# A change to a kernel

A Trainium2 kernel in raw Bass. Each change is traced through the code before it is run; then its result is given, and at the end why.

## The inputs

From the reference program:

~~~python
D_MODEL = 1024
BATCH = 1
SEQ = 512
DEPTH = 2
CTX_LEN = 256
GRID_W = 64
N_POOL_GROUPS = 4
POOL_GROUP = 128
POOL_WIDTH = N_POOL_GROUPS * POOL_GROUP
POOL_WINDOWS = (2, 4, 8, 16)
GLA_HEADS = 4
GLA_DK = 64
GLA_DV = 128
GLA_KW = GLA_HEADS * GLA_DK
GLA_VW = GLA_HEADS * GLA_DV
GATE_RANK = 16
GATE_TAU = 16.0
CHUNK = 64
D_FF = 2816
N_MOD = 9
EPS = 1e-6
OFF_K = 0
OFF_V = OFF_K + GLA_KW
OFF_AF = OFF_V + GLA_VW
OFF_AB = OFF_AF + GATE_RANK
OFF_Q = OFF_AB + GATE_RANK
OFF_R = OFF_Q + GLA_KW
OFF_POOL = OFF_R + GLA_VW
OFF_GP = OFF_POOL + POOL_WIDTH
OFF_GG = OFF_GP + D_MODEL
IN_COLS = OFF_GG + D_MODEL
kernel_name = "hybrid_pool_gla_macaron_dit"
_drawn_inputs = setup_inputs
def setup_inputs(seed: int = 0) -> dict:
    key = jax.random.key(seed)
    ks = jax.random.split(key, 24)
    f32 = jnp.float32
    L = DEPTH
    def nrm(k, shape, fan):
        return jax.random.normal(k, shape, f32) * (fan ** -0.5)
    def near_one(k, shape):
        return 1.0 + 0.02 * jax.random.normal(k, shape, f32)
    def small(k, shape, s):
        return s * jax.random.normal(k, shape, f32)
    return {
        "x": jax.random.normal(ks[0], (BATCH, SEQ, D_MODEL), f32),
        "c": jax.random.normal(ks[1], (BATCH, D_MODEL), f32),
        "ctx": jax.random.normal(ks[2], (BATCH, CTX_LEN, D_MODEL), f32),
        "c_ctx": jax.random.normal(ks[3], (D_MODEL,), f32),
        "w_mod": nrm(ks[4], (L, D_MODEL, N_MOD * D_MODEL), D_MODEL),
        "b_mod": small(ks[5], (L, N_MOD * D_MODEL), 0.02),
        "norm_w": near_one(ks[6], (L, 3, D_MODEL)),
        "ffn1_up": nrm(ks[7], (L, D_MODEL, 2 * D_FF), D_MODEL),
        "ffn1_down": nrm(ks[8], (L, D_FF, D_MODEL), D_FF),
        "w_in": nrm(ks[9], (L, D_MODEL, IN_COLS), D_MODEL),
        "w_af_up": nrm(ks[10], (L, GATE_RANK, GLA_KW), GATE_RANK),
        "b_af": small(ks[11], (L, GLA_KW), 0.1),
        "w_ab_up": nrm(ks[12], (L, GATE_RANK, GLA_KW), GATE_RANK),
        "b_ab": small(ks[13], (L, GLA_KW), 0.1),
        "gla_norm_w": near_one(ks[14], (L, GLA_DV)),
        "pool_w": nrm(ks[15], (L, N_POOL_GROUPS, POOL_GROUP, POOL_GROUP), POOL_GROUP),
        "pool_scale": near_one(ks[16], (L, POOL_WIDTH)),
        "w_br_pool": nrm(ks[17], (L, POOL_WIDTH, D_MODEL), POOL_WIDTH),
        "w_br_gla": nrm(ks[18], (L, GLA_VW, D_MODEL), GLA_VW),
        "w_out": nrm(ks[19], (L, D_MODEL, D_MODEL), D_MODEL),
        "ffn2_up": nrm(ks[20], (L, D_MODEL, 2 * D_FF), D_MODEL),
        "ffn2_down": nrm(ks[21], (L, D_FF, D_MODEL), D_FF),
        "final_norm_w": near_one(ks[22], (D_MODEL,)),
    }
def setup_inputs(seed=0):
    import zlib
    import numpy as np
    out = dict(_drawn_inputs(seed))
    spreads = {}
    factors = {'b_af': 3.124, 'b_ab': 3.597, 'gla_norm_w': 8.0, 'pool_scale': 6.014, 'final_norm_w': 2.82}
    for name, (base, spread) in spreads.items():
        noise = np.random.default_rng([zlib.crc32(name.encode()), seed]).standard_normal(out[name].shape)
        drawn = base * np.exp(spread * noise) if base else spread * noise
        out[name] = __import__('jax').numpy.asarray(drawn.astype(out[name].dtype))
    for name, factor in factors.items():
        out[name] = (out[name] * factor).astype(out[name].dtype)
    return out
~~~

## The kernel

This version passes the check below. Parts that the changes do not touch are left out, as marked.

~~~python
from contextlib import ExitStack
import numpy as np
import concourse.bass as bass
from concourse import mybir
P = 128
D = 1024
SEQ = 512
CTX = 256
NT = SEQ + CTX
DEPTH = 2
GRID_W = 64
GRID_H = SEQ // GRID_W
# ... lines 13 to 20 left out
CHUNK = 64
# ... lines 22 to 33 left out
DC = D // P
# ... lines 35 to 37 left out
MODC = N_MOD * DC
MODJ = MODC // 2
START_JOBS = 2 * DC // 2
# ... lines 41 to 48 stand in the diff
BLK = 32
JOB_COLS = 2 * 2 * P // BLK
# ... lines 51 to 57 left out
ds = bass.ds
# ... lines 59 to 66 left out
BOTH = ((0, SEQ), (SEQ, CTX))
LATENT = ((0, SEQ),)
LATENT_HALVES = ((0, SEQ // 2), (SEQ // 2, SEQ // 2))
def groups_of(layer, ffn):
    return QUARTERS if (layer, ffn) in FAST else THIRDS
def make_plan():
    plan, unit, pair, job, fast_pairs = [], 0, 0, START_JOBS, 0
    def add(kind, layer, pairs, ffn=0, third=0, jobs=0, units=None, parts=BOTH, ahead=None, fast=False):
        nonlocal unit, pair, job, fast_pairs
        units = 2 * pairs if units is None else units
        plan.append(dict(kind=kind, layer=layer, ffn=ffn, third=third, unit=unit, pair=pair, parts=parts, ahead=ahead,
                         pairs=pairs, units=units, job=job if plan else job - 2, jobs=jobs, fast=fast, first_fast=fast_pairs))
        unit, pair, job = unit + units, pair + pairs, job + jobs
        fast_pairs += pairs if fast else 0
    def add_ffn(layer, ffn, jobs):
        end = layer == DEPTH - 1 and ffn == 1
        parts = LATENT if end else BOTH
        groups = groups_of(layer, ffn)
        for t, (_, n) in enumerate(groups):
            add("up", layer, n, ffn, t, jobs[2 * t], parts=parts,
# ... lines 87 to 112 stand in the diff
    return [two("k", OFF_K, 0), [("a", OFF_AF, 2 * RANK, 0)], two("q", OFF_Q, 0), two("v", OFF_V, 0), two("v", OFF_V, 1)]
def fill_units():
# ... lines 115 to 117 left out
FILL = 8
SLOTS = 12
# ... lines 120 to 125 stand in the diff
KEND_ORDER = ((0, 1), (1, 1), (0, 0), (1, 0))
FWD = [*range(SEQ // CHUNK, NCH), *range(SEQ // CHUNK)]
# ... lines 128 to 130 left out
def gla_slot(l, kind, pr=0, i=0):
# ... lines 132 to 144 left out
def parts_of(kind, layer, what=None):
    if layer == DEPTH - 1 and (kind in ("gates", "out") or what in ("q", "r", "u")):
        return LATENT
    return BOTH
def phase_parts(ph):
    return ph["parts"]
def build(nc, t):
    plan = make_plan()
# ... lines 153 to 160 left out
    wraw = sb("wraw", [P, 4, DC, P])
# ... lines 162 to 172 left out
    cond = sb("cond", [P, 2 * DC])
    eps = sb("eps", [P, 1])
    fold = sb("fold", [P, BLK])
    tok = sb("tok", [P, HEADS * NBLK])
    class Layout:
        def __init__(self):
            self.stack, self.n = ExitStack(), 0
        def __call__(self, name, shape, dt=F32):
            return self.stack.enter_context(nc.sbuf_tensor(name, shape, dt))
        def skip(self, kib, name):
            return self(name, [P, kib * 256])
        def done(self):
            self.stack.close()
    lay = Layout()
# ... lines 187 to 195 left out
    lay = Layout()
# ... lines 197 to 204 left out
    lay = Layout()
# ... lines 206 to 208 left out
    lay = Layout()
# ... lines 210 to 216 left out
    lay = Layout()
    lay.skip(129, "pad_mod")
    modraw = lay("modraw", [P, 2, DC // 2, 2 * P])
    macc = lay("macc", [P, 2, 2 * P])
# ... lines 221 to 226 stand in the diff
    whi_more = lay("whi_more", [P, 2, DC, P], F32R)
    wlo_more = lay("wlo_more", [P, 2, DC, P], F32R)
    lay.done()
    lay = Layout()
# ... lines 231 to 242 left out
    lay = Layout()
# ... lines 244 to 246 left out
    lay = Layout()
# ... lines 248 to 250 left out
    lay = Layout()
# ... lines 252 to 266 left out
    lay = Layout()
# ... lines 268 to 278 left out
    lay = Layout()
# ... lines 280 to 284 left out
    lay = Layout()
# ... lines 286 to 288 left out
    lay = Layout()
# ... lines 290 to 295 left out
    def bank(b, c0=0, n=512):
        return ps[:, 512 * b + c0:512 * b + c0 + n]
# ... lines 298 to 304 left out
    w_used = sem("w_used")
# ... lines 306 to 308 left out
    m_ready = sem("m_ready")
# ... lines 310 to 320 left out
    mod_loaded = [sem(f"mod_loaded{i}") for i in range(2)]
# ... lines 322 to 326 left out
    mod_step = sem("mod_step")
    mod_sum = sem("mod_sum")
    mod_turned = sem("mod_turned")
    mod_reduced = sem("mod_reduced")
# ... lines 331 to 408 left out
    pool_step = sem("pool_step")
    dve_step = sem("dve_step")
    act_step = sem("act_step")
    def repeat(eng, start, end, first, body):
        if first and start < end:
            body(start)
            start += 1
        if end - start == 1:
            body(start)
        elif end > start:
            with eng.Fori(start, end) as i:
                body(i)
    def segments(ph):
        if ph is plan[-1]:
# ... lines 423 to 428 stand in the diff
        j = j0 + ph["jobs"] // 2
        return [(a, b, w) for a, b, w in ((0, j0, False), (j0, j, True), (j, ph["pairs"] // 2, False)) if a < b]
    def at_least(eng, s, value):
        if not isinstance(value, int) or value > 0:
            eng.wait_ge(s, value)
# ... lines 434 to 463 left out
    def following(ph):
        nxt = plan[plan.index(ph) + 1]
        return nxt, {"proj": 1}.get(nxt["kind"], 2 * nxt["ffn"])
    def norm_parts(nxt):
        before = plan[plan.index(nxt) - 1] if nxt is not plan[0] else nxt
        return before["ahead"] or phase_parts(nxt)
    def tail_slots(ph, s):
        unit = ph["unit"] + DC // 2 + s
        return (whi, wlo, unit % 2) if s < 2 else (whi_more, wlo_more, s - 2)
# ... lines 473 to 478 stand in the diff
        return HIDDEN * (2 * l + ffn) + DC * (l + ffn) + sum(n for _, n in groups_of(l, ffn)[:third])
    def m_base_merge(l):
        return m_base(l, 1) - DC
# ... lines 482 to 490 left out
    def is_fast(ph):
        return (ph["layer"], ph["ffn"]) in FAST and ph["kind"] in ("up", "down")
# ... lines 493 to 498 left out
    def fast_next(ph, i, h):
        if not isinstance(i, int) or not is_fast(ph) or ph["kind"] != "down" or 2 * i + h + 1 < ph["pairs"]:
            return None
        nxt = plan[plan.index(ph) + 1]
# ... lines 503 to 513 left out
    def loaded(unit):
        if isinstance(unit, int):
            for ph in plan:
                if ph["kind"] == "down" and is_fast(ph) and ph["unit"] <= unit < ph["unit"] + ph["units"]:
                    return slice(0, groups_of(ph["layer"], ph["ffn"])[ph["third"]][1]), slice(0, P)
                if ph["kind"] == "proj" and unit == ph["unit"] + 2:
                    return slice(0, DC), slice(0, 3 * LOW)
        return slice(0, DC), slice(0, P)
# ... lines 522 to 526 left out
    def raw_quarter(unit, part, of=wraw):
# ... lines 528 to 552 left out
        unit = ph["unit"] + 1
# ... lines 554 to 558 left out
    def jobs_pending(ph):
        before = plan[plan.index(ph) - 1] if ph is not plan[0] else ph
        return before if before["jobs"] and ph is not plan[0] else None
    def batches_before(ph):
        return sum(1 for p in plan[:plan.index(ph)] if p["jobs"])
    def peeled(ph, a):
        return (a == 0 and (follows_norm(ph) or ph["kind"] == "gates" or jobs_pending(ph) is not None)) \
            or (a == 1 and ph is plan[0]) or is_fast(ph)
    def proj_tensor(pe, l, u0, p0, unit_products, first_pair, inside):
        unit = u0
        for n, units in enumerate(proj_pairs()):
            pair = p0 + n
            pe.wait_ge(pair_free, pair - 1)
# ... lines 572 to 575 left out
            for s, (what, _, _, _) in enumerate(units):
                outs = [(pt, pair_ps(pair % 2, s, pt)) for pt in parts_of("proj", l, what)]
                mm = unit_products(unit, unit % 2, DC, hhi, hlo, outs, None)
                mm.then_inc(w_used, 1)
                if unit - u0 in UNIT_JOBS:
                    job, g = UNIT_JOBS[unit - u0]
# ... lines 582 to 622 left out
        for j, (what, _, _, _) in enumerate(fill_units()):
# ... lines 624 to 760 left out
        unit = 0
# ... lines 762 to 799 left out
        fill, done = fill_units(), 0
# ... lines 801 to 847 left out
        unit = u0 + AHEAD + 1
# ... lines 849 to 883 left out
    def gates_ahead_scalar(act, l, split_branch):
        c = blocks(l) * P
        for g in range(4):
            act.wait_ge(misc_ready, MISC * l + 9 + g)
            nc.scalar.activation(yphi[:, g * NT:g * NT + c], ps[:, 512 * pool_ps(g):512 * pool_ps(g) + c], ACT.Copy,
                                 scale=vecs[:, l, ROW_PS + g:ROW_PS + g + 1]).then_inc(yp_hi, 1)
        split_branch()
        for h in range(HEADS):
            act.wait_ge(oy_ready, 4 * l + h + 1)
            nc.scalar.activation(yghi[:, h * NT:h * NT + c], kq[:, h // 2 + 2 * (h % 2), 0:c],
                                 ACT.Copy).then_inc(yghi_ready, 1)
# ... lines 895 to 898 left out
        unit = 0
# ... lines 900 to 979 left out
        ins = nc.vector.tensor_tensor(qbd[r, d, h, 0:c], kq[r, 2 + pr, 0:c], qbd[r, d, h, 0:c], ALU.mult)
# ... lines 981 to 984 left out
        done = 0
# ... lines 986 to 1016 left out
        unit = u0 + AHEAD + 1
# ... lines 1018 to 1058 left out
    def gates_ahead_vector(dve, l, buf, split_branch):
        c = blocks(l) * P
        for g in range(4):
            dve.wait_ge(yp_hi, 4 * l + g + 1)
            nc.vector.scalar_tensor_tensor(
                out=yplo[:, g * NT:g * NT + c], in0=ps[:, 512 * pool_ps(g):512 * pool_ps(g) + c],
                scalar=vecs[:, l, ROW_PS + g:ROW_PS + g + 1], in1=yphi[:, g * NT:g * NT + c].bitcast(F32),
                op0=ALU.mult, op1=ALU.subtract).then_inc(misc_free, 1)
        split_branch()
        for h in range(HEADS):
            dve.wait_ge(obc_ready, 4 * l + (1, 3, 3, 4)[h])
            dve.wait_ge(oscaled, 4 * l + h + 1)
            nc.vector.scalar_tensor_tensor(
                out=kq[:, h // 2 + 2 * (h % 2), 0:c], in0=onorm_ps(h, buf)[:, 0:c], scalar=vecs[:, l, ROW_GN:ROW_GN + 1],
                in1=bsum[:, h, 0:c], op0=ALU.mult, op1=ALU.mult).then_inc(oy_ready, 1)
            if h:
                split_output(dve, l, h - 1, c)
        split_output(dve, l, HEADS - 1, c)
# ... lines 1077 to 1080 left out
    with ctx:
        block = ctx.enter_context(nc.Block())
# ... lines 1083 to 1098 stand in the diff
                else:
                    at_least(sp, lo_split, unit - 3)
                sp.dma_start(wraw[:, slot, 0:k, 0:cols], src).then_inc(w_loaded[slot], 16)
# ... lines 1102 to 1106 left out
            for l in range(DEPTH):
                for name, row in (("b_mod", ROW_BMOD), ("norm_w", ROW_NORM), ("b_af", ROW_BAF),
# ... lines 1109 to 1112 left out
                    sp.dma_start(vrow[row:row + src.shape[0], l, :], src).then_inc(s_rows, 16)
            sp.dma_start(vrow[ROW_X1:ROW_X1 + DC, 0, :], t["c"][0].rearrange("(r q) -> r q", q=P)).then_inc(s_rows, 16)
            sp.dma_start(vrow[ROW_X2:ROW_X2 + DC, 0, :], t["c_ctx"].rearrange("(r q) -> r q", q=P)).then_inc(s_rows, 16)
# ... lines 1116 to 1124 left out
            for ph in plan:
                l, kind, u0, j0 = ph["layer"], ph["kind"], ph["unit"], ph["job"]
                f0, fk = groups_of(l, ph["ffn"])[ph["third"]]
                up = t["ffn1_up" if ph["ffn"] == 0 else "ffn2_up"][l].rearrange("(c p) n -> p c n", p=P)
                down = t["ffn1_down" if ph["ffn"] == 0 else "ffn2_down"][l].rearrange("(c p) n -> p c n", p=P)
# ... lines 1130 to 1133 left out
                if kind == "proj":
# ... lines 1135 to 1142 left out
                    for odd in h_ready:
                        sp.wait_ge(odd, DC * (3 * l + 2))
                    sp.dma_start(reset[:], t["const_reset"].partition_broadcast(P)).then_inc(s_mix, 16)
                    sp.dma_start(recs[:], t["const_pool"].partition_broadcast(P)).then_inc(s_mix, 16)
                    sp.wait_ge(set_up, 2 + l)
                    for r in range(0, 3 * LOW, LOW):
                        sp.dma_start(wup[r:r + RANK, 0, :], t["w_af_up"][l]).then_inc(s_mix, 16)
                        sp.dma_start(wup[r + RANK:r + LOW, 1, :], t["w_ab_up"][l]).then_inc(s_mix, 16)
                    for _, col, m, _ in todo[3:]:
                        load_unit(unit, unit % 4, w_in[:, :, col:col + m], DC, m)
                        unit += 1
# ... lines 1154 to 1160 stand in the diff
                                    continue
                                unit = u0 + 4 * i + 2 * h + s
                                slot = (u0 + 2 * h + s) % 4
                                if kind == "up":
                                    src, k = up[:, :, ds((f0 + 2 * i + h) * P + s * D_FF, P)], DC
                                elif kind == "down":
                                    src, k = down[:, f0:f0 + fk, ds((4 * i + 2 * h + s) * P, P)], fk
                                elif kind == "out":
                                    src, k = w_out[:, :, ds((4 * i + 2 * h + s) * P, P)], DC
                                elif h == 0:
# ... lines 1171 to 1179 stand in the diff
                        sp.dma_start(w_row[:], t["final_norm_w"].partition_broadcast(P)).then_inc(w_row_loaded, 16)
                for j in fast_pairs(ph):
# ... lines 1182 to 1191 left out
            for b in range(XBLK):
                sp.wait_ge(out_row[b % 2], b // 2 + 1)
                sp.dma_start(t["out"][0, b * P:(b + 1) * P, :], orow[:, b, :]).then_inc(stored, 16)
            sp.wait_ge(stored, 16 * XBLK)
        @block.tensor
        def _(pe):
# ... lines 1198 to 1291 left out
            def norm_spread(n, parts, jobs):
                pe.wait_ge(mod_done, jobs)
                pe.wait_ge(rec_ready, n + 1)
                for pt in parts:
                    for b in part_blocks(pt):
                        mm = nc.tensor.transpose(bank(6, b * P, P), tok[:, b:b + 1].to_broadcast([P, P]), ident[:])
                mm.then_inc(bc_ready, 1)
# ... lines 1299 to 1308 stand in the diff
                pe.wait_ge(s_x[b], 16)
                at_least(pe, xt_used, b - 1)
# ... lines 1311 to 1351 left out
            def second_half(n_ph):
                if n_ph == 0:
                    return first_inside
                def inside(n_pt, k):
                    before = plan[n_ph - 1]
# ... lines 1357 to 1365 left out
            def products_ahead(ph, s, part, kk):
# ... lines 1367 to 1370 left out
                first = part is ph["ahead"][0]
# ... lines 1372 to 1386 left out
            def fast_tensor(ph):
                unit_at_start = ph["unit"]
                for j in fast_pairs(ph):
                    q, unit, p = fast_at(ph, j)
                    pe.wait_ge(pair_free, p - 1)
                    for r, which in enumerate((0, 1, 2, 3, 2, 3, 0)):
# ... lines 1393 to 1413 left out
                        for k in range(DC // 2):
                            mm = nc.tensor.matmul(out, fast_lo_at(unit_at_start, unit, r)[:, k, :], fast_moving(r, k)[0],
                                                  start=False, stop=k == DC // 2 - 1, skip_group_check=True)
                        if r < FAST_TERMS - 1:
# ... lines 1418 to 1423 stand in the diff
                products_ahead(ph, 0, ph["ahead"][1], kk)
                norm_sum_ahead(ph, 0)
                products_ahead(ph, 1, ph["ahead"][1], kk)
# ... lines 1427 to 1429 left out
            for n_ph, ph in enumerate(plan):
                l, kind, u0, p0, j0 = ph["layer"], ph["kind"], ph["unit"], ph["pair"], ph["job"]
# ... lines 1432 to 1439 left out
                for a, b, jobs in segments(ph):
                    def body(i, jobs=jobs):
                        for h in range(2):
                            pair, buf = p0 + 2 * i + h, (p0 + h) % 2
# ... lines 1444 to 1451 left out
                            for s in range(2):
# ... lines 1453 to 1456 left out
                                first = h == 0 and s == 0
# ... lines 1458 to 1462 left out
                                elif kind == "out":
                                    wait = (m_ready, m_base_merge(l) + 1) if first else None
# ... lines 1465 to 1474 left out
                                mm.then_inc(w_used, 1)
                                if ph is plan[-1] and s == 0 and i + h:
                                    turn_rows(ph, 2 * i + h - 1)
                                if first and isinstance(i, int) and i == 0 and jobs_pending(ph):
                                    mod_sums(jobs_pending(ph))
                            if gates_first:
                                pe.wait_ge(oy_ready, 4 * l + 3)
                    repeat(pe, a, b, peeled(ph, a), body)
                if fast_pairs(ph):
                    fast_tensor(ph)
                if ph["ahead"]:
                    tail(ph, fk if kind == "down" else DC)
                if ph is plan[-1]:
                    turn_rows(ph, DC // 2 - 1)
# ... lines 1489 to 1498 stand in the diff
                hi, _, slot = tail_slots(ph, s)
                act.wait_ge(w_loaded[unit % 4], w_load_count(unit, unit % 4))
                if s < 2:
                    act.wait_ge(w_used, unit - 1)
                else:
                    act.wait_ge(w_used, ph["unit"])
                    act.wait_ge(mod_done, jobs_before(ph))
                k, n = loaded(unit)
                nc.scalar.activation(hi[:, slot, k, n], wraw[:, unit % 4, k, n], ACT.Copy).then_inc(hi_split, 1)
            def square_ahead(ph, s, half):
                t0, c = ph["ahead"][half]
                j = DC // 2 + s
                if half and s % 2:
                    act.wait_ge(pair_free, ph["pair"] + 3 + s // 2)
# ... lines 1513 to 1517 left out
            def tail(ph):
# ... lines 1519 to 1525 left out
                nxt = plan[plan.index(ph) + 1]
# ... lines 1527 to 1671 left out
            for n_ph, ph in enumerate(plan):
# ... lines 1673 to 1679 left out
                for a, b, jobs in segments(ph):
                    def body(i, jobs=jobs):
                        for h in range(2):
# ... lines 1683 to 1695 stand in the diff
                                for r in range(FAST_TERMS):
                                    fast_hi(fast, 0, r)
                            if makes_t(ph) and 2 * i + h < 2:
                                t_his(ph, (4 * i + 2 * h, 4 * i + 2 * h + 1))
                            if kind == "up":
                                act.wait_ge(w_used, unit + 2)
# ... lines 1702 to 1705 left out
                                act.wait_ge(pair_free, pair + 1)
                                nc.scalar.activation(m_of(ph)[0][:, ds((2 * i + h) * NT, c)], mtmp_of(ph, h)[:, 0:c],
                                                     ACT.Copy).then_inc(mhi_done, 1)
                            elif kind == "gates" and h == 0:
                                act.wait_ge(w_used, unit + 2)
                                act.wait_ge(pair_free, pair)
# ... lines 1712 to 1726 left out
                            elif last_norm_out(ph):
                                t0 = parts[0][0]
                                for s in range(2):
                                    k = ph["used"] + 4 * i + 2 * h + s
                                    act.wait_ge(pair_free, pair + 1)
                                    at_least(act, sq_used, k - 1)
                                    nc.scalar.activation(sq[:, s, t0:t0 + c], x[:, ds((4 * i + 2 * h + s) * NT + t0, c)],
                                                         ACT.Square).then_inc(sq_ready, 1)
                    repeat(act, a, b, peeled(ph, a), body)
                if fast_pairs(ph):
                    fast_scalar(ph)
                if ph["ahead"]:
                    tail(ph)
            row_squares_out(DC // 2 - 1)
# ... lines 1741 to 1746 left out
                nc.scalar.activation(orow[:, b, :], orow[:, b, :], ACT.Copy,
                                     scale=tok[:, 4 * XBLK + b:4 * XBLK + b + 1]).then_inc(out_row[0], 1)
# ... lines 1749 to 1786 stand in the diff
                    ins = nc.vector.tensor_tensor(
                        modv[:, at:at + 2 * (n1 - n0)].rearrange("p (j h) -> p j h", h=2), sums[:, :, c, :],
                        vecs[:, layer, row:row + 2 * (n1 - n0)].rearrange("p (j h) -> p j h", h=2), ALU.add)
                ins.then_inc(mod_done, n1 - n0)
# ... lines 1791 to 1794 left out
            def first_modulation(g):
                dve.wait_ge(mod_sum, START_JOBS // GROUPS * (g + 1))
                halves = lambda v: v.rearrange("p (t j) -> p t j", j=DC)[:, :, 2 * g:2 * g + 2]
                for e in range(2):
                    at = e * DEPTH * MODC
# ... lines 1800 to 1950 left out
            def fast_lo_term(ph, j, r):
                q, unit, _ = fast_at(ph, j)
                first = ph["unit"]
# ... lines 1954 to 1964 left out
            def fast_vector(ph):
# ... lines 1966 to 1973 left out
                def m_lo(j):
                    q = fast_at(ph, j)[0]
                    dve.wait_ge(mhi_done, m0 + j + 1)
                    nc.vector.tensor_tensor(mlo_fast[:, j * NT:(j + 1) * NT], mtmp_fast[:, q % 2],
                                            mhi_fast[:, j * NT:(j + 1) * NT].bitcast(F32),
                                            ALU.subtract).then_inc(m_ready, 1)
                for j in fast_pairs(ph):
                    q, unit, p = fast_at(ph, j)
                    done = (FAST_TERMS - 1) * q
# ... lines 1983 to 1990 left out
                        m_lo(j - 1)
# ... lines 1992 to 1997 stand in the diff
                    fast_lo_term(ph, j, 6 if j else 5)
                    if more:
                        fast_sums(ph, j + 1, range(3))
                    dve.wait_ge(term_done, done + 4)
# ... lines 2002 to 2007 left out
                    dve.wait_ge(term_done, done + 5)
                    nc.vector.tensor_tensor(stmp_fast[:, HALF:NT], fast_bank(p, 2), u2[:], ALU.add).then_inc(late_a, 1)
# ... lines 2010 to 2012 left out
                    dve.wait_ge(term_done, done + 6)
# ... lines 2014 to 2056 left out
            for n_ph, ph in enumerate(plan):
                l, kind, u0, p0, j0 = ph["layer"], ph["kind"], ph["unit"], ph["pair"], ph["job"]
# ... lines 2059 to 2075 left out
                s0 = m0 - DC * (l + ph["ffn"])
                for a, b, jobs in segments(ph):
# ... lines 2078 to 2106 stand in the diff
                                if 2 * i + h in (1, 2):
                                    t_los(ph, ((0, 1), (2, 3))[2 * i + h - 1])
                            if kind == "up":
# ... lines 2110 to 2117 left out
                                nc.vector.tensor_tensor(m_of(ph)[1][:, ds((2 * i + h) * NT, c)], mtmp_of(ph, h)[:, 0:c],
                                                        m_of(ph)[0][:, ds((2 * i + h) * NT, c)].bitcast(F32),
                                                        ALU.subtract).then_inc(m_ready, 1)
# ... lines 2121 to 2140 left out
                            else:
                                dve.wait_ge(w_used, unit + 2)
                                dve.wait_ge(pair_free, pair)
# ... lines 2144 to 2148 left out
                                dve.wait_ge(pair_free, pair + 1)
                                nc.vector.tensor_tensor(mf[:, 1, ds(i * NT, c)], mf[:, 0, ds(i * NT, c)],
                                                        mf[:, 1, ds(i * NT, c)], ALU.add).then_inc(merge_ready, 1)
                                dve.wait_ge(mhi_done, m_base_merge(l) + i + 1)
                                nc.vector.tensor_tensor(mlo[:, ds(i * NT, c)], mf[:, 1, ds(i * NT, c)],
                                                        mhi[:, ds(i * NT, c)].bitcast(F32),
                                                        ALU.subtract).then_inc(m_ready, 1)
                    repeat(dve, a, b, peeled(ph, a), body)
                if fast_pairs(ph):
                    fast_vector(ph)
                if ph["ahead"]:
                    tail(ph)
            weigh_rows(DC // 2 - 1)
            dve.wait_ge(out_sq, XBLK * DC // 2)
            rstd = tok[:, 4 * XBLK:5 * XBLK]
            nc.vector.tensor_reduce(rstd, tok[:, 0:4 * XBLK].rearrange("p (b q) -> p b q", q=4),
                                    mybir.AxisListType.X, ALU.add).then_inc(out_sum, 1)
# ... lines 2166 to 2173 left out
        def _(pool):
# ... lines 2175 to 2328 left out
~~~

## The check

Each version is built for the chip and then run in the instruction-level simulator with its race detector on. The run must end, and the outputs must be finite and agree with the reference within bounds. A version can fail by a data race, a semaphore race, a deadlock, NaN or inf, wrong values, a read of memory that it has not written, or a refusal by the build. The simulator fills memory that was never written with NaN and refuses most reads of bytes that still belong to an earlier tile.

## Change 1, to the kernel above

~~~diff
--- before.py
+++ after.py
@@ -41,8 +41,11 @@
 HALF = NT // 2
 HIDDEN = D_FF // P
 THIRDS = ((0, 8), (8, 8), (16, 6))
-QUARTERS = ((0, 6), (6, 4), (10, 6), (16, 6))
-FAST = {(1, 0): 1}
+QUARTERS = ((0, 6), (6, 6), (12, 4), (16, 6))
+FAST = {(0, 1): 1, (1, 0): 1}
+FFN_JOBS = {(0, 0): (6, 4, 8, 4, 6, 0), (0, 1): (6, 0, 0, 3, 0, 0, 0, 0), (1, 0): (6, 0, 0, 3, 0, 0, 0, 0),
+            (1, 1): (4, 0, 0, 0, 0, 0)}
+GATES_JOBS = DC - 1
 FAST_TERMS = 7
 SQ_ADDED = DC - 2
 GROUPS = 4
@@ -87,26 +90,15 @@
                 fast=t >= FAST.get((layer, ffn), len(groups)))
             add("down", layer, DC // 2, ffn, t, jobs[2 * t + 1], parts=parts,
                 ahead=BOTH if t == len(groups) - 1 and not end else None)
-    left = DEPTH * MODJ - START_JOBS
     for layer in range(DEPTH):
         for ffn in range(2):
-            first = layer == 0 and ffn == 0
             if ffn == 1:
                 add("proj", layer, 6, units=17)
-                add("gates", layer, 2 * DC, parts=parts_of("gates", layer))
+                add("gates", layer, 2 * DC, parts=parts_of("gates", layer), jobs=GATES_JOBS)
                 add("out", layer, DC // 2, parts=parts_of("out", layer),
                     ahead=BOTH if layer < DEPTH - 1 else LATENT_HALVES)
-            jobs = []
-            slots = [n for _, k in groups_of(layer, ffn) for n in (k, DC // 2)]
-            for s, n in enumerate(slots):
-                room = n if not first else n - 2 if s == 0 else n
-                if s == len(slots) - 1 or s >= 2 * FAST.get((layer, ffn), len(slots)) - 1:
-                    room = 0
-                take = min(room, left)
-                jobs.append(take)
-                left -= take
-            add_ffn(layer, ffn, jobs)
-    assert left == 0
+            add_ffn(layer, ffn, FFN_JOBS[layer, ffn])
+    assert job == DEPTH * MODJ
     return plan
 def proj_pairs():
     two = lambda what, off, i: [(what, off + (2 * i + s) * P, P, 2 * i + s) for s in range(2)]
@@ -120,6 +112,7 @@
 NEVER = 10 ** 9
 UNIT_JOBS = {3: ("z", 0), 4: ("z", 1), 5: ("z", 2), 6: ("z", 3), 7: ("vt", 0), 8: ("vt", 1)}
 MISC = 12
+SUMS = 448
 LOW = 2 * RANK
 MIX = 16 * 8
 KV_STEPS = NCH - 1
@@ -221,6 +214,17 @@
     turned = lay("turned", [P, 4 * P])
     lay.skip(4, "pad_mred")
     mred = lay("mred", [P, 2, 8, JOB_COLS])
+    lay.done()
+    lay = Layout()
+    lay.skip(96, "pad_mod_down")
+    modraw_down = lay("modraw_down", [P, 2, DC // 2, 2 * P])
+    lay.skip(37, "pad_macc_down")
+    macc_down = lay("macc_down", [P, 2, 2 * P])
+    turned_down = lay("turned_down", [P, 4 * P])
+    lay.done()
+    lay = Layout()
+    lay.skip(144, "pad_macc_gates")
+    macc_gates = lay("macc_gates", [P, 2, 2 * P])
     lay.done()
     lay = Layout()
     lay.skip(129, "pad_more")
@@ -423,6 +427,10 @@
             return [(a, a + 1, False) for a in range(ph["pairs"] // 2)]
         if ph["fast"]:
             return []
+        if ph["kind"] == "gates":
+            return [(0, 1, False), (1, DC, True)]
+        if ph["kind"] == "down" and is_fast(ph) and not ph["ahead"]:
+            return [(0, ph["pairs"] // 2, False)]
         if ph["ahead"]:
             return [(0, 1, False)]
         j0 = 1 if ph is plan[0] else 0
@@ -473,6 +481,28 @@
     def jobs_of(ph):
         n0 = ph["job"] + (2 if ph is plan[0] else 0)
         return n0, n0 + ph["jobs"]
+    def hosts(ph, i, h, jobs):
+        return 2 * i + h < ph["jobs"] if ph["kind"] == "down" and is_fast(ph) else jobs
+    def job_at(ph, i, h):
+        return ph["job"] + (i - 1 if ph["kind"] == "gates" else 2 * i + h)
+    def hole(ph, n):
+        return wraw[:, (ph["unit"] + 2 + n) % 4, DC // 2:DC].rearrange("p k n -> p (k n)")
+    def slabs(ph):
+        return 4 if ph["kind"] == "gates" else 2
+    def slab_at(ph, s):
+        if ph["kind"] == "gates":
+            return hole(ph, s % 2).rearrange("p (k n) -> p k n", n=2 * P)
+        return (modraw_down if ph["kind"] == "down" and is_fast(ph) else modraw)[:, s]
+    def slab_count(ph, job, s):
+        before = sum(p["jobs"] * slabs(p) // 2 for p in plan[:plan.index(ph)])
+        each = slabs(ph) // 2
+        return 16 * each * job + 16 * (before - each * jobs_of(ph)[0] + s // 2 + 1)
+    def mod_work(ph):
+        if ph["kind"] == "gates":
+            return macc_gates, hole(ph, 1)
+        return (macc_down, turned_down[:]) if ph["kind"] == "down" and is_fast(ph) else (macc, turned[:])
+    def mred_at(ph):
+        return 1 if ph["kind"] == "gates" else plan.index(ph) % 2
     def jobs_before(ph):
         return min(ph["job"] + ph["jobs"], DEPTH * MODJ)
     def m_base(l, ffn, third=0):
@@ -1083,16 +1113,23 @@
         @block.sync
         def _(sp):
             wm = [t["w_mod"][l].rearrange("(c p) n -> p c n", p=P) for l in range(DEPTH)]
-            def load_mod(job, layer, unit):
-                at_least(sp, w_used, unit)
-                for half in range(2):
+            def load_mod(ph, job):
+                layer = (ph["job"] >= MODJ) * 1
+                if ph["kind"] == "down":
+                    sp.wait_ge(m_ready, m_base(ph["layer"], ph["ffn"], ph["third"] + 1))
+                elif ph["kind"] == "up":
+                    at_least(sp, w_used, ph["unit"])
+                n = slabs(ph)
+                for s in range(n):
                     if isinstance(job, int) and job == START_JOBS:
                         sp.wait_ge(mod_done, START_JOBS)
+                    elif n == 4 and s == 1:
+                        sp.wait_ge(mod_reduced, job - START_JOBS)
                     else:
-                        sp.wait_ge(mod_step, 2 * DC * (job - START_JOBS) - DC * (1 - half))
-                    sp.dma_start(modraw[:, half], wm[layer][:, DC // 2 * half:DC // 2 * (half + 1),
-                                                            ds((job - layer * MODJ) * 2 * P, 2 * P)]
-                                 ).then_inc(mod_loaded[half], 16)
+                        sp.wait_ge(mod_step, 2 * DC * (job - START_JOBS) + 2 * DC // n * (s - 1))
+                    sp.dma_start(slab_at(ph, s), wm[layer][:, DC // n * s:DC // n * (s + 1),
+                                                           ds((job - layer * MODJ) * 2 * P, 2 * P)]
+                                 ).then_inc(mod_loaded[s % 2], 16)
             def load_unit(unit, slot, src, k, cols=P):
                 if isinstance(unit, int) and fast_unit(unit - 4):
                     sp.wait_ge(w_used, unit - 3)
@@ -1154,7 +1191,7 @@
                     continue
                 for a, b, jobs in segments(ph):
                     def body(i, jobs=jobs):
-                        nxt = sp.snap((i + 1) * P) if kind == "gates" else 0
+                        nxt = 0 if kind != "gates" else (i + 1) * P if isinstance(i, int) else sp.snap((i + 1) * P)
                         for h in range(2):
                             for s in range(2):
                                 if ph is plan[0] and isinstance(i, int) and i == h == 0:
@@ -1171,9 +1208,11 @@
                                     src, k = w_in[:, :, ds(OFF_GP + s * D - P + nxt, P)], DC
                                 else:
                                     src, k = (w_pool, w_gla)[s][:, :, ds(nxt - P, P)], 4
+                                if kind == "out" and h == 1 and s == 0:
+                                    sp.wait_ge(mod_reduced, jobs_before(ph) - START_JOBS)
                                 load_unit(unit, slot, src, k)
-                            if jobs:
-                                load_mod(j0 + 2 * i + h, (j0 >= MODJ) * 1, u0)
+                            if hosts(ph, i, h, jobs) and (h or kind != "gates"):
+                                load_mod(ph, job_at(ph, i, h))
                     repeat(sp, a, b, (ph is plan[0] and a < 2) or is_fast(ph), body)
                     if ph is plan[-1] and a == 0:
                         sp.wait_ge(w_used, u0)
@@ -1299,10 +1338,11 @@
             def mod_sums(ph):
                 n0, n1 = jobs_of(ph)
                 pe.wait_ge(mod_reduced, n1 - START_JOBS)
-                at = plan.index(ph) % 2, n0 - ph["job"], n1 - ph["job"]
+                at = mred_at(ph), n0 - ph["job"], n1 - ph["job"]
                 for q in range(P // BLK):
-                    mm = nc.tensor.matmul(bank(6, 0, 4 * (n1 - n0))[BLK * q:BLK * (q + 1)], fold[:],
-                                          mred[:, at[0], at[1]:at[2], q:JOB_COLS:P // BLK], start=True, stop=True)
+                    mm = nc.tensor.matmul(bank(6, SUMS, 4 * (n1 - n0))[BLK * q:BLK * (q + 1)], fold[:],
+                                          mred[:, at[0], at[1]:at[2], q:JOB_COLS:P // BLK], start=True, stop=True,
+                                          skip_group_check=True)
                 mm.then_inc(mod_sum, 1)
             pe.wait_ge(s_ident, 16)
             for b in range(NBLK):
@@ -1418,6 +1458,8 @@
                             mm.then_inc(term_done, 1)
                         else:
                             mm.then_inc(w_used, 2)
+                        if r == j == 0 and jobs_pending(ph):
+                            mod_sums(jobs_pending(ph))
             def tail(ph, kk):
                 for s in range(DC // 2):
                     products_ahead(ph, s, ph["ahead"][0], kk)
@@ -1489,10 +1531,10 @@
         @block.scalar
         def _(act):
             steps = Steps(act, act_step)
-            def split_hi(unit, slot4, slot2, used=None):
+            def split_hi(unit, slot4, slot2, used=None, chunks=DC):
                 act.wait_ge(w_loaded[slot4], w_load_count(unit, slot4))
                 at_least(act, w_used, unit - 1 if used is None else used)
-                k, n = loaded(unit)
+                k, n = loaded(unit) if chunks == DC else (slice(0, chunks), slice(0, P))
                 nc.scalar.activation(whi[:, slot2, k, n], wraw[:, slot4, k, n], ACT.Copy).then_inc(hi_split, 1)
             def split_hi_ahead(ph, s):
                 unit = ph["unit"] + DC // 2 + s
@@ -1683,13 +1725,14 @@
                             pair, buf = p0 + 2 * i + h, (p0 + h) % 2
                             unit = u0 + 4 * i + 2 * h
                             if kind == "gates" and h == 0 and isinstance(i, int) and i == 0:
-                                gates_ahead_scalar(act, l, lambda: split_hi(unit + 2, (u0 + 2) % 4, u0 % 2))
+                                gates_ahead_scalar(act, l, lambda: split_hi(unit + 2, (u0 + 2) % 4, u0 % 2, chunks=4))
                             fast = fast_next(ph, i, h)
                             for s in range(1, 3):
                                 if not (isinstance(i, int) and ph is plan[-1] and 2 * i + h == ph["pairs"] - 1 and s == 2) \
                                         and not is_split_ahead(ph, i, h, s) and not is_branch_ahead(ph, i, h, s) \
                                         and not (fast and s == 2):
-                                    split_hi(unit + s, (u0 + 2 * h + s) % 4, (u0 + s) % 2)
+                                    split_hi(unit + s, (u0 + 2 * h + s) % 4, (u0 + s) % 2,
+                                             chunks=4 if kind == "gates" and h + s == 2 else DC)
                             if follows_norm(ph) and is_fast(ph) and h == 0 and isinstance(i, int) and i == 0:
                                 shift_rows(ph, 3 * l + 2 * ph["ffn"])
                             if fast:
@@ -1749,38 +1792,41 @@
         @block.vector
         def _(dve):
             steps = Steps(dve, dve_step)
-            def split_lo(unit, slot4, slot2):
+            def split_lo(unit, slot4, slot2, chunks=DC):
                 dve.wait_ge(hi_split, unit + 1)
-                k, n = loaded(unit)
+                k, n = loaded(unit) if chunks == DC else (slice(0, chunks), slice(0, P))
                 nc.vector.tensor_tensor(wlo[:, slot2, k, n], wraw[:, slot4, k, n], whi[:, slot2, k, n].bitcast(F32),
                                         ALU.subtract).then_inc(lo_split, 1)
-            def mod_accumulate(job, half):
-                dve.wait_ge(mod_loaded[half], 16 * job + (16 - 16 * START_JOBS))
-                for k in range(DC // 2 * half, DC // 2 * (half + 1)):
+            def mod_accumulate(ph, job, s):
+                dve.wait_ge(mod_loaded[s % 2], slab_count(ph, job, s))
+                acc, _ = mod_work(ph)
+                per = DC // slabs(ph)
+                for k in range(per * s, per * (s + 1)):
                     for c in range(2):
                         if k == 0:
-                            ins = nc.vector.tensor_scalar(macc[:, c, :], modraw[:, 0, 0, :],
+                            ins = nc.vector.tensor_scalar(acc[:, c, :], slab_at(ph, s)[:, 0, :],
                                                           cond[:, c * DC:c * DC + 1], None, ALU.mult)
                         else:
                             dve.wait_ge(mod_step, 2 * DC * (job - START_JOBS) + 2 * k - 1 + c)
                             ins = nc.vector.scalar_tensor_tensor(
-                                out=macc[:, c, :], in0=modraw[:, half, k % (DC // 2), :],
-                                scalar=cond[:, c * DC + k:c * DC + k + 1], in1=macc[:, c, :],
+                                out=acc[:, c, :], in0=slab_at(ph, s)[:, k % per, :],
+                                scalar=cond[:, c * DC + k:c * DC + k + 1], in1=acc[:, c, :],
                                 op0=ALU.mult, op1=ALU.add)
                         ins.then_inc(mod_step, 1)
             def mod_reduce(ph, job, i, h):
+                acc, turn = mod_work(ph)
                 dve.wait_ge(mod_step, DC * 2 * (job + 1 - START_JOBS))
-                nc.vector.transpose(turned[:], macc[:].rearrange("p c n -> p (c n)")).then_inc(mod_turned, 1)
+                nc.vector.transpose(turn, acc[:].rearrange("p c n -> p (c n)")).then_inc(mod_turned, 1)
                 dve.wait_ge(mod_turned, job + 1 - START_JOBS)
-                at = JOB_COLS * (8 * (plan.index(ph) % 2) + h)
-                nc.vector.tensor_reduce(mred[:].rearrange("p a j n -> p (a j n)")[:, ds(2 * JOB_COLS * i + at, JOB_COLS)],
-                                        turned[:].rearrange("p (j n) -> p j n", n=BLK),
+                at = JOB_COLS * 8 * mred_at(ph)
+                nc.vector.tensor_reduce(mred[:].rearrange("p a j n -> p (a j n)")[:, ds(JOB_COLS * (job_at(ph, i, h) - ph["job"]) + at, JOB_COLS)],
+                                        turn.rearrange("p (j n) -> p j n", n=BLK),
                                         mybir.AxisListType.X, ALU.add).then_inc(mod_reduced, 1)
             def mod_finish(ph):
                 n0, n1 = jobs_of(ph)
                 layer = (n0 >= MODJ) * 1
                 dve.wait_ge(mod_sum, START_JOBS + batches_before(ph) + 1)
-                sums = bank(6, 0, 4 * (n1 - n0)).rearrange("p (j c h) -> p j c h", c=2, h=2)
+                sums = bank(6, SUMS, 4 * (n1 - n0)).rearrange("p (j c h) -> p j c h", c=2, h=2)
                 row = ROW_BMOD + 2 * (n0 - layer * MODJ)
                 for c in range(2):
                     at = c * DEPTH * MODC + 2 * n0
@@ -1992,6 +2038,8 @@
                     dve.wait_ge(term_done, done + 2)
                     dve.wait_ge(first_kept, q + 1)
                     steps.link(nc.vector.tensor_tensor(u2[:], fast_bank(p, 1), u2[:], ALU.add))
+                    if j == 0 and jobs_pending(ph):
+                        mod_finish(jobs_pending(ph))
                     fast_lo_term(ph, j, 5 if j else 4)
                     dve.wait_ge(term_done, done + 3)
                     nc.vector.tensor_tensor(late, fast_bank(p, 2), u2[:], ALU.add).then_inc(fifth_read, 1)
@@ -2078,29 +2126,33 @@
                     def body(i, jobs=jobs):
                         for h in range(2):
                             pair, buf = p0 + 2 * i + h, (p0 + h) % 2
-                            unit, job = u0 + 4 * i + 2 * h, j0 + 2 * i + h
+                            unit, job = u0 + 4 * i + 2 * h, job_at(ph, i, h)
+                            hosted = hosts(ph, i, h, jobs)
                             if kind == "gates" and h == 0 and isinstance(i, int) and i == 0:
-                                gates_ahead_vector(dve, l, buf, lambda: split_lo(unit + 2, (u0 + 2) % 4, u0 % 2))
+                                gates_ahead_vector(dve, l, buf, lambda: split_lo(unit + 2, (u0 + 2) % 4, u0 % 2, chunks=4))
                             fast = fast_next(ph, i, h)
                             if not is_split_ahead(ph, i, h, 1):
-                                split_lo(unit + 1, (u0 + 2 * h + 1) % 4, (u0 + 1) % 2)
+                                split_lo(unit + 1, (u0 + 2 * h + 1) % 4, (u0 + 1) % 2,
+                                         chunks=4 if kind == "gates" and h else DC)
                             if fast:
                                 fast_sums(fast, 0, range(3))
                                 fast_lo_term(fast, 0, 0)
                                 fast_sums(fast, 0, (3,))
                                 fast_lo_term(fast, 0, 1)
-                            if jobs:
-                                mod_accumulate(job, 0)
+                            if hosted:
+                                mod_accumulate(ph, job, 2 * h if kind == "gates" else 0)
                             if not (isinstance(i, int) and ph is plan[-1] and 2 * i + h == ph["pairs"] - 1) \
                                     and not is_branch_ahead(ph, i, h, 2) and not fast:
-                                split_lo(unit + 2, (u0 + 2 * h + 2) % 4, u0 % 2)
+                                split_lo(unit + 2, (u0 + 2 * h + 2) % 4, u0 % 2,
+                                         chunks=DC if kind != "gates" or h else 4)
                             if h == 0 and isinstance(i, int) and i == 0 and jobs_pending(ph):
                                 mod_finish(jobs_pending(ph))
                                 if needs_gates:
                                     make_gates()
-                            if jobs:
-                                mod_accumulate(job, 1)
-                                mod_reduce(ph, job, i, h)
+                            if hosted:
+                                mod_accumulate(ph, job, 2 * h + 1 if kind == "gates" else 1)
+                                if h or kind != "gates":
+                                    mod_reduce(ph, job, i, h)
                             if makes_t(ph):
                                 if 2 * i + h < 2:
                                     t_sums(ph, (4 * i + 2 * h, 4 * i + 2 * h + 1))
~~~

### Trace

1. The diff, hunk by hunk.
 - Constants: `QUARTERS` reordered, `FAST` gains `(0, 1): 1`, `FFN_JOBS` and `GATES_JOBS = DC - 1` added.
 - `make_plan`: greedy job placement replaced by the tables; the gates phases carry jobs.
 - `SUMS = 448`, a column offset in PSUM bank 6.
 - Layouts: new SBUF `modraw_down`, `macc_down`, `turned_down`, `macc_gates`.
 - `segments`: gates gives (0,1) and (1,DC); a fast down without ahead gives one segment.
 - Helpers: `hosts`, `job_at`, `hole` (upper half of two `wraw` slots), `slabs`, `slab_at`, `slab_count`, `mod_work`, `mred_at`.
 - SP: `load_mod` by slabs on `mod_loaded`, `mod_step`, `mod_reduced`; a new wait in "out".
 - PE: `mod_sums` at column 448, also called from `fast_tensor`.
 - ACT and DVE: splits of four chunks; accumulate and reduce use the helpers; `mod_finish` reads at `SUMS` and is also called in `fast_vector`.

2. Does the job total close? START_JOBS is 8. The (0,0) entry gives 6+4+8+4+6 = 28, reaching 36. Gates 0 takes 7 (jobs 36..42), (0,1) takes 9 (43..51), (1,0) takes 9 (52..60), gates 1 takes 7 (61..67), and (1,1) takes 4 (68..71). The end is 72 = 2*36, so `assert job == DEPTH * MODJ` holds. No phase crosses job 36, so `(ph["job"] >= MODJ) * 1` gives one layer per phase; plan[0] starts at 6 and its first real job is 8.

3. Are the holes free? In gates, units with h = 1 load four chunks into slots (u0+2)%4 and (u0+3)%4. `hole` is chunks 4:8 there: 4*128 = 512 floats, viewed as two rows of 256, matching a source of DC//4 = 2 chunks by 256 columns. The prior owners are eight-chunk proj units u0-2 and u0-1. The first `load_mod` comes at i = 1, h = 1, after `at_least(sp, lo_split, unit - 3)` for units u0+6 and u0+7, so those owners are split. The gates splits now read only `chunks=4` of those slots: h = 0, s = 2 and h = 1, s = 1 both have h + s == 2. In "out", the load at h = 1, s = 0 waits for `mod_reduced` of all gates jobs before refilling the slots. The holes close.

4. Do the slab counts and waits agree? A gates job issues slabs 0..3, two increments of 16 on each `mod_loaded`. `slab_count` gives 16*2*(job-n0) + 16*(before + s//2 + 1), which is the same count. Slab 2 waits for mod_step of 16*(job-8)+4, meaning slab 0 is consumed (two k by two c). Slab 3 waits for +8, so slab 1 is consumed. Slab 1 waits for `mod_reduced` at job-8, because hole 1 also holds the transpose. Slab 0 waits for -4, meaning slab 2 of the previous job is consumed. No two DMAs on one `mod_loaded` semaphore are in flight unconsumed within the phase.

5. Can SP and DVE wait on each other in gates? At trip i, SP loads units 4i..4i+3, needing splits only through 4i-1, then issues the slabs. DVE splits 4i+1, takes slab 0, splits 4i+2, takes slab 1, splits 4i+3, takes slab 2, then splits 4i+4. Unit 4i+4 is loaded after slab 3 is issued, and slab 3 needs only slab 1 consumed. At the last trip i = 7, job_at is n0+6, and slab 3 still follows slab 1. No cycle.

6. Do the new buffers fit where they are put? The skips count KiB per partition: `[P, kib * 256]` in fp32. The first layout runs: pad to 129; `modraw` 2*4*256*4 = 8192 bytes, to 137; `macc` 2048, to 139; `turned` 2048, to 141; skip 4, to 145. `mred` is [P, 2, 8, JOB_COLS] with JOB_COLS = 2*2*128//32 = 16, so 1024 bytes: 145 to 146. As a cross-check, `whi_more` and `wlo_more` run from 129 for 16 KiB and end at 145, just below `mred`.
 `macc_down` starts at 96+8+37 = 141 and `turned_down` ends at 145, so both miss `mred`. What else lives at 96..104 during a fast down is in left-out layouts.
 `macc_gates` follows `skip(144)` and takes 2*256*4 = 2048 bytes: 144 to 146. Its row c = 0 is 144..145 and its row c = 1 is 145..146, exactly the bytes of `mred`.

7. Does that overlap hurt live data? `mred_at` returns 1 for gates, so results go to `mred[:, 1, ...]`, floats 128..255 of `mred`. That is `macc_gates[:, 1, 128:256]`. Run gates 0:
 - Job 36 (i = 1): the accumulation ends, the transpose copies `macc_gates` into hole 1, and `tensor_reduce` writes floats 128..143 (`JOB_COLS * (job - ph["job"]) + 128`). At this point the result is correct.
 - Job 37 (i = 2): at k = 0, c = 1, `tensor_scalar` writes `acc[:, 1, :]`, all 256 floats. Floats 128..143, job 36's result, are gone. Its own reduce then writes 144..159.
 - Job 42 (i = 7): the last accumulation overwrites everything from jobs 36..41, then writes floats 224..239.
 So `mred[:, 1, 0:6]` holds job 42's raw accumulator columns; only entry 6 is correct.

8. Is anything reading `mred` between jobs, so that the loss would be harmless? `mod_sums` is called once per batch, in "out" after gates, with `pe.wait_ge(mod_reduced, n1 - START_JOBS)`, and reads `mred[:, 1, 0:7, ...]` for all seven jobs. No earlier read exists in the printed lines. The fold matmul therefore sums wrong numbers for jobs 36..41, and `mod_finish` writes them to `modv` as the first modulation columns of layer 1. Gates 1 does the same with jobs 61..66, which feed the last FFN's modulation.

9. Could it appear as a race first? Both writers of the shared bytes are Vector instructions on one queue; the Trainium skill calls the VectorE queue strict FIFO. PE reads only after the final `mod_reduced`, and the last accumulator writes precede that reduce through the `mod_step` and `mod_turned` waits. The reduce of one job and the next job's first write are same-engine writes with several cross-engine waits between. A race report is possible but less likely than a plain value error. Every byte read was written, and the values are finite.

10. The remaining places. `bank(6, SUMS, 28)` ends at column 476, inside the bank. In "out", `mod_finish` precedes the pair-0 vector work in DVE order. For fast ups, `mod_sums` sits after r == j == 0 and `mod_finish` after a later wait on `term_done`; both occur once per batch. For the fast down with 3 jobs, `hosts` admits pairs 0, 1 and 2 with Python integers, because segment (0,2) is peeled to body(0) and body(1). The fast buffers' addresses are left out, so no claim is made there.

11. Weighing. The certain fault on every schedule is `macc_gates` at 144..146 KiB covering `mred` at 145..146 KiB while six gates results per layer wait there. It orders cleanly, stays finite, and corrupts layer 1's modulation by amounts of the order of the values themselves. The forecast is wrong values, with a reported race as the smaller alternative.

Verdict before the run: it gives wrong values (chance of passing: 5 in 100).

### Result

The version read memory that it had not written, or went out of bounds.

~~~text
RuntimeError: Attempt to read data for sbuf tensor mred (id: 51) accessed memory that's potentially conflicting with
  - macc_gates (line 174, 
~~~

## Trying a fix

Step 7 found this. The message's `mred` is the sums buffer at 145 to 146 KiB, and `macc_gates` at 144 to 146 KiB was written over it. The simulator refuses the conflicting read before wrong values appear. The message is cut at line 174 of its trace.

~~~diff
--- before.py
+++ after.py
@@ -222,8 +222,4 @@
     macc_down = lay("macc_down", [P, 2, 2 * P])
     turned_down = lay("turned_down", [P, 4 * P])
-    lay.done()
-    lay = Layout()
-    lay.skip(144, "pad_macc_gates")
-    macc_gates = lay("macc_gates", [P, 2, 2 * P])
     lay.done()
     lay = Layout()
@@ -489,8 +485,8 @@
         return wraw[:, (ph["unit"] + 2 + n) % 4, DC // 2:DC].rearrange("p k n -> p (k n)")
     def slabs(ph):
-        return 4 if ph["kind"] == "gates" else 2
+        return DC if ph["kind"] == "gates" else 2
     def slab_at(ph, s):
         if ph["kind"] == "gates":
-            return hole(ph, s % 2).rearrange("p (k n) -> p k n", n=2 * P)
+            return hole(ph, 0).rearrange("p (k n) -> p k n", n=2 * P)[:, s % 2:s % 2 + 1]
         return (modraw_down if ph["kind"] == "down" and is_fast(ph) else modraw)[:, s]
     def slab_count(ph, job, s):
@@ -500,5 +496,5 @@
     def mod_work(ph):
         if ph["kind"] == "gates":
-            return macc_gates, hole(ph, 1)
+            return hole(ph, 1).rearrange("p (c n) -> p c n", n=2 * P), hole(ph, 0)
         return (macc_down, turned_down[:]) if ph["kind"] == "down" and is_fast(ph) else (macc, turned[:])
     def mred_at(ph):
@@ -1124,5 +1120,5 @@
                     if isinstance(job, int) and job == START_JOBS:
                         sp.wait_ge(mod_done, START_JOBS)
-                    elif n == 4 and s == 1:
+                    elif n == DC and s == 0:
                         sp.wait_ge(mod_reduced, job - START_JOBS)
                     else:
@@ -1798,9 +1794,12 @@
                 nc.vector.tensor_tensor(wlo[:, slot2, k, n], wraw[:, slot4, k, n], whi[:, slot2, k, n].bitcast(F32),
                                         ALU.subtract).then_inc(lo_split, 1)
-            def mod_accumulate(ph, job, s):
-                dve.wait_ge(mod_loaded[s % 2], slab_count(ph, job, s))
+            def mod_accumulate(ph, job, part):
                 acc, _ = mod_work(ph)
                 per = DC // slabs(ph)
-                for k in range(per * s, per * (s + 1)):
+                span = DC // 4 if ph["kind"] == "gates" else DC // 2
+                for k in range(span * part, span * (part + 1)):
+                    s = k // per
+                    if k % per == 0:
+                        dve.wait_ge(mod_loaded[s % 2], slab_count(ph, job, s))
                     for c in range(2):
                         if k == 0:
~~~

The gates accumulator moves into hole 1. Hole 0 takes eight one-chunk slabs in turn and then the transpose, so no unseen layout is touched. Slab 0 waits for the previous reduce, and later slabs wait for the chunk two earlier. The count is 64 per job on each `mod_loaded`. Slab 7 needs only chunk 5, which comes before the split of unit 4i+4, so no cycle arises. The risks are register use on SP and unseen addresses of the fast-down buffers. Chance of passing: 62 in 100.

The patched version failed with a data race.

~~~text
PsumBankConflict: PSUM bank conflict (core 0): DVE READ(ps) and the earlier PE WRITE(ps) both use PSUM bank 6, partitions 0-31, and nothing orders them: the earlier instruction is PE instruction #7712 and engine DVE is only synchronized with PE instructions through #7688. Two engines may not access one 2048-byte PSUM bank within the same 32-partition quadrant at the same time, reads included and whether or not their bytes overlap (here partitions 0-127 on PE and 0-127 on DVE): the bank is one single-ported RAM per partition and the hardware does not arbitrate. On trn2 the NEFF runs to completion and NRT reports TRAINIUM_NC_ERROR_TYPE_PSUM_COLLISION (NRT_EXEC_COMPLETED_WITH_ERR, code 1004), a colliding read can return corrupted data and a colliding Activation or DVE write is mostly dropped; measured for every pairing of a PE write, an Activation read or write and a DVE read or write in one block, clean across quadrants and across banks. Order the two with a semaphore wait, or put them on different banks. (neuron-cc's scheduler fences such pairs, in a pass concourse does not run; Tile 
~~~

### A second try, on top of the first

The first fault is gone and a second one, hidden by it, shows. DVE reads bank 6 with no order after PE instruction #7712, being synchronized only through #7688. The change added `mod_sums` after term 0 in `fast_tensor` and `mod_finish` after `term_done` reaches `done + 2`, which is the end of term 1. PE meanwhile starts r = 2 and r = 3, and one of these likely writes bank 6, since `fast_bank` is left out. Column 448 keeps the bytes apart, not the bank. The message is cut after "Tile". Bank 6 has to stay quiet between term 1 and the read. PE can wait for `mod_done` before r = 2, because `mod_finish` needs only terms 0 and 1. In "out", `norm_spread` already waits for `mod_done`.

~~~diff
--- before.py
+++ after.py
@@ -1427,4 +1427,6 @@
                     pe.wait_ge(pair_free, p - 1)
                     for r, which in enumerate((0, 1, 2, 3, 2, 3, 0)):
+                        if r == 2 and j == 0 and jobs_pending(ph):
+                            pe.wait_ge(mod_done, jobs_before(jobs_pending(ph)))
                         out = fast_bank(p, which)
                         if r < FAST_TERMS - 1:
~~~

Every PE write from r = 2 on now follows the bank 6 reads of `mod_finish`, and term 1 is already behind the `done + 2` wait. The awaited value is the end of the pending batch, which `mod_finish` reaches. A cycle would need a left-out step before `first_kept` to depend on r = 2, which is unlikely. A later bank 6 conflict or an overlap of the fast-down buffers may still be hidden. Chance of passing: 66 in 100.

The patched version passed the check.

The run confirms that neither message returns; the patched version was not run on a chip. Both faults are cured. The new wait rests on a guess at `fast_bank`: the printed lines do not show whether term 2 or a later one is the first to write bank 6 after the sums. Slab 0 of a next gates job now waits for the previous reduce. "line 174 of its trace" is false: by count it is the failing version's `return self.stack.enter_context(...)`. No printed place still needs mending.

## Why change 1 failed

The first rule is the check's own: most reads of bytes that still belong to another tile are refused, whatever their values. Before the change gates carried no jobs, so no accumulator stood at 144 KiB. By the code a chip would be harmed too (not run): six of seven jobs' sums per gates phase would be accumulator contents.

The second rule is in the Trainium skill's PSUM page: two engines may not access one bank in the same quadrant at once, even at different bytes. A wait on `mod_sum` orders the sums, not the products that PE issues after them. Before the change a fast FFN carried jobs only in its first "up" phase, so its batch was summed and finished in the "down" phase and `fast_tensor` had no `mod_sums`. On a chip the collision can corrupt the read and end the run with an error.

The trace in hindsight. Steps 6 to 8 reach the first fault, and their arithmetic recounts correctly. Step 9 goes wrong: "Every byte read was written, and the values are finite" asks only whether something wrote the bytes, not under which name. The check as stated "refuses most reads of bytes that still belong to an earlier tile". Step 7 had already shown entries 0 to 5 of `mred[:, 1]` last written through `macc_gates`, so a read through `mred` had to be refused before any output could be compared. Step 11 repeats the slip in ranking wrong values first and a race second.

Step 10 closed `mod_sums` on bank 6 by its column range, and in the fast phases by counting one call of each per batch. The run of the first try shows that this was not enough: it had to ask which PE writes follow `mod_sums` before `mod_finish` reads the bank. The patched version answers that with a wait. With `fast_bank` left out, the printed lines could raise the question but not settle it.

To carry over. When a change places a new SBUF buffer by a hand-counted skip, add up its byte range against every buffer live at that time. If bytes shared by two buffers are read under one name after a write under the other, expect this simulator to refuse the read before wrong values can be compared. In PSUM, disjoint columns do not separate two engines: order every access to a shared bank and quadrant, including writes issued after the awaited one.
